# A change to a kernel

A Trainium2 kernel in raw Bass. Each change is traced through the code before it is run; then its result is given, and at the end why.

## The inputs

From the reference program:

~~~python
D_MODEL = 1024
BATCH = 1
SEQ = 512
DEPTH = 1
CHUNK = 64
N_META = 16
Q_BLOCK = 128
EPS = 1e-6
NEG_INF = -1e30
ROPE_BASE = 10000.0
FOX_HEADS = 8
FOX_HEAD_DIM = D_MODEL // (2 * FOX_HEADS)
FOX_WIDTH = FOX_HEADS * FOX_HEAD_DIM
MLA_HEADS = 8
MLA_NOPE_DIM = 64
MLA_ROPE_DIM = 32
MLA_V_DIM = D_MODEL // (2 * MLA_HEADS)
MLA_Q_RANK = D_MODEL // 4
MLA_KV_RANK = D_MODEL // 8
MLA_QK_DIM = MLA_NOPE_DIM + MLA_ROPE_DIM
MLA_WIDTH = MLA_HEADS * MLA_V_DIM
D_MIX = FOX_WIDTH + MLA_WIDTH
IN_SPLITS = (FOX_WIDTH, FOX_WIDTH, FOX_WIDTH, FOX_HEADS, FOX_WIDTH,
             MLA_Q_RANK, MLA_KV_RANK, MLA_ROPE_DIM, MLA_WIDTH)
D_IN = sum(IN_SPLITS)
CTX_LEN = 256
GRID_W = 64
D_MIX_2 = D_MODEL
HEAD_DIM = 64
ATT_HEADS = 8
ATT_KV_HEADS = 2
GQA_GROUP = ATT_HEADS // ATT_KV_HEADS
D_ATT = ATT_HEADS * HEAD_DIM
D_ATT_KV = ATT_KV_HEADS * HEAD_DIM
ATT_SCALE = HEAD_DIM ** -0.5
ROPE_THETA = 10000.0
ROPE_PAIRS = HEAD_DIM // 4
RWKV_HEADS = 8
RWKV_HEAD = 64
D_DECAY_LORA = 64
def setup_inputs(seed=0):
    out = dict(first_inputs(seed))
    for name, value in second_inputs(seed + 1).items():
        if name != "x":
            out[name + "_2"] = value
    return out
def setup_inputs(seed=0):
    import zlib
    import numpy as np
    out = dict(_drawn_inputs(seed))
    spreads = {}
    factors = {'q_norm': 4.3,
     'kv_norm': 2.828,
     'ctx_2': 4.161,
     'c_ctx_2': 3.316,
     'b_ada_2': 7.604,
     'q_gain_2': 8.0,
     'k_gain_2': 8.0,
     'decay_up_2': 8.0,
     'iclr_a0_2': 5.594,
     'iclr_up_2': 3.306,
     'k_k_2': 3.521,
     'k_a_2': 3.224,
     'lnx_g_2': 8.0,
     'lnx_b_2': 54.134,
     'ln1_b_2': 2.947,
     'ln2_b_2': 2.918}
    for name, (base, spread) in spreads.items():
        noise = np.random.default_rng([zlib.crc32(name.encode()), seed]).standard_normal(out[name].shape)
        drawn = base * np.exp(spread * noise) if base else spread * noise
        out[name] = __import__('jax').numpy.asarray(drawn.astype(out[name].dtype))
    for name, factor in factors.items():
        out[name] = (out[name] * factor).astype(out[name].dtype)
    return out
~~~

## The kernel

This version passes the check below. Parts that the changes do not touch are left out, as marked.

~~~python
from contextlib import ExitStack
import concourse.bass as bass
from concourse import mybir
F32 = mybir.dt.float32
ALU = mybir.AluOpType
ACT = mybir.ActivationFunctionType
AX = mybir.AxisListType.X
P = 128
D = 1024
KT = D // P
SEQ, META, CTX = 512, 16, 256
QT = SEQ // P
# ... lines 13 to 18 left out
RING = 4
SLOT = KT * 512
BANK = 512
# ... lines 22 to 24 left out
DECAY = 0.6065306597126334
NEG = -1e30
CONST = {}
# ... lines 28 to 35 left out
VEC = {}
# ... lines 37 to 39 left out
    VEC[_name] = (_at, _w)
# ... lines 41 to 79 left out
MAXF = (229344 - 16512) // 4 - RING * SLOT - 64
def place():
    placed, at = [], {}
# ... lines 83 to 85 left out
    for name, size, a, b in sorted(LIVES, key=order):
        off = MAXF - size if name == "xring" else 0
        for o, s in sorted((o, s) for o, s, pa, pb in placed if not (b < pa or pb < a)):
            if off + size <= o:
                break
            off = max(off, o + s)
        placed.append((off, size, a, b))
        at[name] = (off, size)
# ... lines 94 to 130 left out
def unit_list(w):
# ... lines 132 to 136 left out
    part = {"fq": (0, 512), "fk": (512, 512), "fv": (1024, 512), "fgate": (1544, 512), "cqkv": (2056, 416),
# ... lines 138 to 165 left out
def program(nc, w, out):
    at, top = place()
    with ExitStack() as ctx:
        arena = ctx.enter_context(nc.sbuf_tensor("arena", [P, top], F32))
        ring = ctx.enter_context(nc.sbuf_tensor("ring", [P, RING, SLOT], F32))
        PS = ctx.enter_context(nc.psum_tensor("PS", [P, 8 * BANK], F32))
        x1_dram = nc.dram_tensor("x1_scratch", (P, 4 * D), F32, kind="Internal").ap()
        sems = {}
        def sem(name):
            if name not in sems:
                sems[name] = ctx.enter_context(nc.semaphore(name))
            return sems[name]
# ... lines 178 to 181 left out
        def T(name, lo=0, n=None, p=(0, P)):
            off, size = at[name]
            assert lo + (size - lo if n is None else n) <= size, name
            return arena[p[0]:p[1], off + lo:off + (size if n is None else lo + n)]
        def C(name, lo=0, n=None, p=(0, P)):
            off, size = CONST[name]
            return T("const", off + lo, size - lo if n is None else n, p)
# ... lines 189 to 191 left out
        def small(n):
            small_at[0] += n
            assert small_at[0] <= 512
            return T("small", small_at[0] - n, n)
        def bank(b, lo=0, n=BANK, p=(0, P)):
            return PS[p[0]:p[1], b * BANK + lo:b * BANK + lo + n]
        def bc(ap, n):
            return ap.unsqueeze(2).broadcast_to([ap.shape[0], ap.shape[1], n])
        def rep(ap, n):
            return ap.unsqueeze(1).broadcast_to([ap.shape[0], n, ap.shape[1]])
        def unit(i):
# ... lines 203 to 206 left out
            where = ring[:, slot, :] if slot < RING else T("xring", (slot - RING) * SLOT, SLOT)
            return where.rearrange("p (k n) -> p k n", k=k)
        units = unit_list(w)
        U_UP, U_OUT, U_IN2, U_OUT2, U_EXP = 19, 21, 23, 29, 31
        st_sum, st_nmean, st_ss, st_var, st_std, st_rstd, st_nb = (small(6) for _ in range(7))
        mx, nbias, rsum, rinv = (small(32) for _ in range(4))
# ... lines 213 to 218 stand in the diff
        m8 = small(8)
        block = ctx.enter_context(nc.Block())
        phase_n = {}
# ... lines 222 to 242 left out
        def last_read(i):
            if i < U_UP:
                name, j = PROJ1_UNITS[i]
                last = (name, j) if name == "ada" else (name, max(a[2] for a in JOBS if a[1] == name))
                return sem("job_done"), [n for n, a in enumerate(JOBS) if a[1:3] == last][0] + 1
# ... lines 248 to 254 left out
            return sem("job_done"), [n for n, j in enumerate(JOBS) if j[1:3] == LAST_OF_UNIT[i]][0] + 1
        @block.sync
        def _(sp):
            sp.dma_start(T("const"), w["consts"]).then_inc(sem("const_loaded"), 16)
            sp.dma_start(T("vec"), w["vecs"]).then_inc(sem("vec_loaded"), 16)
# ... lines 260 to 276 left out
        def stats_act(act, link, tag, srcs, mean, junk):
            for i, (src, n) in enumerate(srcs):
                if mean:
                    act.wait_ge(sem("nmean_ready"), NMEANS[tag] + i + 1)
                link(act.activation(T(junk, 0, D, (0, n)), src, ACT.Square,
                                    bias=st_nmean[0:n, i:i + 1] if mean else 0.0,
# ... lines 283 to 375 left out
        def att_act(act, kind, base, scale):
            for i in range(32 + 2):
                if i < 32:
# ... lines 379 to 383 left out
                    act.activation(prob[:, g % 2, 0:n], PS[:, (g % 2) * 1024:(g % 2) * 1024 + n], ACT.Exp,
                                   bias=nbias[:, i:i + 1], scale=scale, accum_out=rsum[:, i:i + 1])\
                        .then_inc(sem("probs_ready"), 1)
                if i >= 2:
# ... lines 388 to 395 left out
                    act.activation(d, s, ACT.Copy).then_inc(sem("probT_act"), 1)
# ... lines 397 to 500 left out
        def jobs_pe(pe, phase, before=None):
# ... lines 502 to 520 left out
        vT = T("vT").rearrange("p (j t) -> p j t", t=TOK2)
        wal, gl = T("wal"), T("gl")
        def job_empty(e, is_act, name, i, s):
# ... lines 524 to 530 left out
            if name == "fk":
                for q in range(2):
                    half = (q * 64, q * 64 + 64)
# ... lines 534 to 536 left out
            if name == "ada":
                if i >= 2:
                    e.wait_ge(sem("job_done"), 1 + [n for n, j in enumerate(JOBS) if j[1:3] == ("adac", i - 2)][0])
                return copy(T("adarow", i % 2 * 512, 512), bank(A))
            if name == "adac" and i in PERM:
                half, c = (i % 2 * 64, i % 2 * 64 + 64), i // 2 * 8
# ... lines 543 to 575 left out
        def jobs_empty(e, which, phase, after=None):
# ... lines 577 to 609 left out
        hotT = T("hotT").rearrange("p (b t) -> p b t", b=2)
        xinT = T("xinT").rearrange("p (b k c) -> p b k c", b=2, k=KT)
        kkT = T("kkT").rearrange("p (j t) -> p j t", t=TOK2)
# ... lines 613 to 635 stand in the diff
            return T("scan", j * TOK2, TOK2)
        def rep2(ap, n):
            return ap.unsqueeze(1).broadcast_to([ap.shape[0], n, ap.shape[1], ap.shape[2]])
# ... lines 639 to 650 left out
        def rk_prod(j):
            return T("scan", (4 + j) * 512, 512)
        def kk_sq_all(n):
# ... lines 654 to 693 stand in the diff
            for b, t0, n in ((0, 0, 512), (1, 512, 256)):
                for j in range(4):
                    mm = pe.matmul(bank(b, 0, n, (0, 8)), C("headsum", j * 8, 8), kk_sq(j)[:, t0:t0 + n],
# ... lines 697 to 699 left out
            for j in range(4):
                if j >= 2:
                    pe.wait_ge(sem("kk_ready"), j - 1)
                for b, t0, n in ((0, 0, 512), (1, 512, 256)):
                    mm = pe.matmul(bank(4 + b if j % 2 else b, 0, n), C("headspread", j * P, P, (0, 8)),
# ... lines 705 to 769 stand in the diff
                    pe.wait_ge(sem("rw_out"), j - 1)
                A = 3 * (j % 2)
                pe.wait_ge(sem("rk_prod"), j + 1)
                pe.matmul(bank(A + 1), C("blockones"), rk_prod(j), start=True, stop=True)
                pe.matmul(bank(A + 2), T("gateup", j * P, P), gl[:, 0:512], start=True, stop=True)
                pe.wait_ge(*after("yn_ready"))
                for c in range(8):
                    for q in range(2):
                        mm = pe.matmul(bank(A, c * 64, 64, (q * 64, q * 64 + 64)),
                                       yacc[q * 64:q * 64 + 64, j, c, :], C("ident2", 0, 64, (q * 64, q * 64 + 64)),
                                       start=True, stop=True)
                mm.then_inc(sem("rw_cols"), 1)
        def experts_pe(pe):
            def gather(p):
                pe.wait_ge(sem("hot_ready"), p + 1)
                for half in range(2):
                    if p >= 1:
                        pe.wait_ge(sem("xin_dve" if half else "xin_act"), p)
# ... lines 788 to 856 left out
            for e in range(EXP + 1):
# ... lines 858 to 877 left out
                    gate_up(e, 1, u, 1)
                    u += 2
                if e >= 2 and e % 2 == 0:
# ... lines 881 to 900 stand in the diff
                dve.wait_ge(sem("p_ready"), g + 1)
# ... lines 902 to 909 stand in the diff
                                                   in0=kkT[:, :, tok:tok + 64], scalar=-1.0,
                                                   in1=by("Ee", d), op0=ALU.mult, op1=ALU.mult)
                if g >= 4:
                    for d in range(2):
                        tok = step_tok(g, d) - CTX
                        ins = dve.tensor_tensor(alrt[g % 2][:, 1, 4 * d:4 * d + 4, :], rT[:, :, tok:tok + 64],
                                                by("Ei", d), ALU.mult)
                ins.then_inc(sem("rt_ready"), 1)
# ... lines 918 to 920 left out
            add_offsets(0)
            for j in range(4):
                dve.wait_ge(sem("kk_spread"), j + 1)
# ... lines 924 to 976 stand in the diff
                    .then_inc(sem("rk_prod"), 1)
            y3 = T("yacc").rearrange("p (s n) -> p s n", n=64)
            link(dve.tensor_reduce(yst, y3, AX, ALU.add))
            link(dve.tensor_scalar(yst, yst, -1.0 / 64, None, ALU.mult))
            link(dve.tensor_tensor(y3, y3, bc(yst, 64), ALU.add))
# ... lines 982 to 987 left out
            dve.tensor_tensor(y3, y3, bc(yst, 64), ALU.mult).then_inc(stage("yn_ready"), 1)
# ... lines 989 to 991 left out
                link(dve.tensor_tensor(W["U"], vT[:, j, CTX:TOK2], bank(A + 1), ALU.mult))
                dve.wait_ge(sem("yn_affine"), j + 1)
                link(dve.tensor_tensor(rwT[:, j, :], rwT[:, j, :], W["U"], ALU.add))
                dve.tensor_tensor(rwT[:, j, :], rwT[:, j, :], bank(A + 2), ALU.mult).then_inc(sem("rw_out"), 1)
        @block.tensor
        def _(pe):
# ... lines 998 to 1090 left out
            for n in range(2):
                unit_wait(pe, U_OUT2 + n)
                for t in range(4):
                    for k in range(KT):
                        lhs = mixT2[:, k, t * P:t * P + P] if k < 4 else rwT[:, k - 4, t * P:t * P + P]
# ... lines 1096 to 1130 left out
        def _(act):
# ... lines 1132 to 1154 left out
            act.activation(lz, lz, ACT.Ln, bias=1.0).then_inc(stage("logf_ready"), 1)
# ... lines 1156 to 1175 left out
            for k in range(1, 8, 2):
                act.wait_ge(sem("mix_turned"), k + 1)
                act.activation(mixT[:, k, :], bank(k), ACT.Copy).then_inc(sem("mixT_act"), 1)
# ... lines 1179 to 1195 left out
            act.activation(wal[0:64, :], wal[0:64, :], ACT.Tanh).then_inc(sem("wal_ready"), 1)
            act.activation(gl[:, 0:512], gl[:, 0:512], ACT.Sigmoid).then_inc(sem("wal_ready"), 1)
            for t in range(6):
                act.wait_ge(sem("qk_turned"), t + 1)
                b = t % 2
                ins = act.activation(T("gkT", t * P, P), bank(b, 0, P), ACT.Copy)
                if t >= 2:
                    for gg in range(2):
                        lo = gg * 64
                        ins = act.activation(gqT[lo:lo + 64, 4 * gg:4 * gg + 4, (t - 2) * P:(t - 1) * P],
                                             bank(2 + b, 0, 512, (lo, lo + 64)).rearrange("p (j t) -> p j t", j=4),
                                             ACT.Copy)
                ins.then_inc(sem("qkT_ready"), 1)
            phase_end(act)
            att_act(act, "gqa", 64, GQA_SCALE)
# ... lines 1211 to 1243 stand in the diff
                act.wait_ge(sem("rw_cols"), j + 1)
                act.activation(rwT[:, j, :], bank(3 * (j % 2)), ACT.Identity, scale=T("vec", VEC["lnx_g"][0] + j, 1),
                               bias=T("vec", VEC["lnx_b"][0] + j, 1)).then_inc(sem("yn_affine"), 1)
            phase_end(act)
            act.dma_start(T("x2"), x1_dram).then_inc(sem("x1_back"), 16)
            act.dma_start(T("ln1"), w["ln1"].broadcast_to([P, 2 * D])).then_inc(sem("ln1_loaded"), 16)
            act.wait_ge(*after("mix2_turned"))
            act.activation(T("mixT2"), PS[:, 0:2048], ACT.Copy).then_inc(stage("mixT2_ready"), 1)
            act.wait_ge(*after("gt1_rep"))
            act.activation(T("grow"), PS[:, 0:1024], ACT.Copy).then_inc(stage("gt1_ready"), 1)
# ... lines 1254 to 1259 left out
            act.activation(T("grow2"), PS[:, 4 * BANK:6 * BANK], ACT.Copy).then_inc(stage("gt2_ready"), 1)
            act.wait_ge(*after("logits_in"))
            act.activation(T("aff"), T("aff"), ACT.Exp).then_inc(stage("aff_exp"), 1)
            phase_end(act)
            def xin_half(p):
                act.wait_ge(sem("gathered"), 2 * p + 1)
                for k in range(4):
                    ins = act.activation(xinT[:, p % 2, k, :], bank(4, k * P, P), ACT.Identity,
                                         scale=omsc[:, 16 + k:17 + k], bias=mod[:, 24 + k, 0:1])
                ins.then_inc(sem("xin_act"), 1)
            def hot_left(p):
# ... lines 1271 to 1273 left out
                act.activation(hotT[:, p % 2, :], bank(4), ACT.Copy).then_inc(sem("hotT_ready"), 1)
# ... lines 1275 to 1294 left out
            act.dma_start(T("ln2"), w["ln2"].broadcast_to([P, 2 * D])).then_inc(sem("ln2_loaded"), 16)
# ... lines 1296 to 1301 left out
        def _(dve):
            link = chain(dve, "dve_chain")
            dve.memset(T("small"), 1.0).then_inc(stage("small_clear"), 1)
# ... lines 1305 to 1322 left out
            dve.tensor_scalar(z, z, T("vec", VEC["b_f"][0], 1, (0, 8)), None, ALU.add).then_inc(stage("flog_ready"), 1)
# ... lines 1324 to 1389 left out
            def rope_q(name, i):
                dve.wait_ge(sem("slot_dve"), emptied([n for n, j in enumerate(JOBS) if j[1:3] == (name, i)][0])[1])
# ... lines 1392 to 1432 left out
            dve.wait_ge(sem("slot_act"), emptied([n for n, j in enumerate(JOBS) if j[1:3] == ("gkv", 5)][0])[1])
# ... lines 1434 to 1533 left out
            dve.tensor_tensor(aff, lg, bc(rmx, EXP), ALU.subtract).then_inc(stage("logits_in"), 1)
# ... lines 1535 to 1537 left out
            dve.tensor_tensor(aff, aff, bc(rri, EXP), ALU.mult).then_inc(stage("aff_ready"), 1)
# ... lines 1539 to 1583 left out
            def scatter_add(p):
                for t in range(4):
                    for n in range(2):
# ... lines 1587 to 1590 left out
                        to = x2[:, t, n * 512:n * 512 + 512]
                        dve.tensor_tensor(to, to, bank(6 + i % 2), ALU.add).then_inc(sem("added"), 1)
# ... lines 1593 to 1618 left out
        def _(pool):
# ... lines 1620 to 1635 left out
            pool.dma_start(T("norm_post"), w["norm_post"].broadcast_to([P, D])).then_inc(sem("npost_loaded"), 16)
# ... lines 1637 to 1642 left out
            pool.dma_start(T("gains"), w["gains"].broadcast_to([P, 128])).then_inc(sem("gains_loaded"), 16)
# ... lines 1644 to 1655 left out
            phase_end(pool)
            pool.dma_start(lora[0:64], w["decay_up_2"][0].rearrange("d k n -> k d n")).then_inc(sem("lora_loaded"), 16)
            pool.dma_start(lora[64:128], w["iclr_up_2"][0].rearrange("d k n -> k d n")).then_inc(sem("lora_loaded"), 16)
# ... lines 1659 to 1690 stand in the diff
            pool.memset(T("yacc"), 0.0)
# ... lines 1692 to 1702 stand in the diff
            pool.wait_ge(sem("gate_loaded"), 16)
            phase_end(pool)
            phase_end(pool)
# ... lines 1706 to 1730 left out
        lo, o = slice(d * 64, d * 64 + 64), n64
        before = (s < o) if d == 0 else (s > o)
# ... lines 1733 to 1735 left out
        for lv in range(6):
# ... lines 1737 to 1760 left out
        lo, n = VEC[name]
# ... lines 1762 to 1796 left out
~~~

## The check

Each version is built for the chip and then run in the instruction-level simulator with its race detector on. The run must end, and the outputs must be finite and agree with the reference within bounds. A version can fail by a data race, a semaphore race, a deadlock, NaN or inf, wrong values, a read of memory that it has not written, or a refusal by the build. The simulator fills memory that was never written with NaN and refuses most reads of bytes that still belong to an earlier tile.

## Change 1, to the kernel above

~~~diff
--- before.py
+++ after.py
@@ -213,6 +213,7 @@
         gss, gstd, grs = small(44), small(44), small(44)
         mss, mstd, mrs = small(10), small(10), small(10)
         omsc = small(32)
+        kah, kao = small(4), small(4)
         wcs = (small(8), small(8))
         yst, yvar, ystd = small(32), small(32), small(32)
         rmx, rsm, rri = small(4), small(4), small(4)
@@ -613,23 +614,33 @@
         yacc = T("yacc").rearrange("p (j c n) -> p j c n", j=4, n=64)
         lora = T("lora").rearrange("p (d n) -> p d n", d=2)
         SCAN = ("sg", "a", "P", "Ei", "Ev", "Ee", "kd", "alrt0", None, "alrt1", None, "bt", "S", "vN", "R1", "U",
-                "AT", "X", "XT", "Z", "AakT", "ArbT", "ArkT", "bkN", None)
+                "AbT", None, "X", "XT", "Z", "AakT", "ArkT", "bkN", None)
         assert len(SCAN) == N_SCAN
         W = {n: T("scan", i * 512, 512) for i, n in enumerate(SCAN) if n}
         alrt = [T("scan", SCAN.index(f"alrt{b}") * 512, 1024).rearrange("p (a s n) -> p a s n", a=2, n=64)
                 for b in range(2)]
-        bkN = T("scan", SCAN.index("bkN") * 512, 1024).rearrange("p (d a j n) -> p d a j n", d=2, a=2, n=64)
+        bkN = T("scan", SCAN.index("bkN") * 512, 1024).rearrange("p (a d m) -> p d a m", d=2, a=2)
         kkn = T("scan", SCAN.index("AakT") * 512, 2 * TOK2).rearrange("p (b t) -> p b t", b=2)
-        def hcol(d, h):
-            return d * 4 * BANK + h * 256
-        def hb(d, h):
-            return PS[:, hcol(d, h):hcol(d, h) + 256].rearrange("p (j n) -> p j n", n=64)
-        def wide(d, b):
-            return bank(4 * d + b).rearrange("p (j n) -> p j n", n=128)
+        AbT = T("scan", SCAN.index("AbT") * 512, 1024).rearrange("p (s n) -> p s n", n=128)
+        def pcol(b, d, half=0):
+            return (2 * b + d) * BANK + half * 256
+        def pair(b, half=0):
+            return PS[:, 2 * b * BANK:(2 * b + 2) * BANK].rearrange("p (d n) -> p d n", d=2)[:, :, half * 256:
+                                                                                            half * 256 + 256]
+        def pair4(b, half=0):
+            return PS[:, 2 * b * BANK:(2 * b + 2) * BANK].rearrange("p (d s n) -> p d s n", d=2, n=64)[
+                :, :, half * 4:half * 4 + 4, :]
+        def pair_wide(b, part):
+            return PS[:, 2 * b * BANK:(2 * b + 2) * BANK].rearrange("p (d s n) -> p d s n", d=2, n=128)[
+                :, :, :, part * 64:part * 64 + 64]
+        def both(name):
+            return W[name].rearrange("p (d m) -> p d m", d=2)
+        def both4(name):
+            return W[name].rearrange("p (d j n) -> p d j n", d=2, n=64)
+        def masks(name, i=0):
+            return C(name, i * 128, 128).rearrange("p (d n) -> p d n", d=2).unsqueeze(2).broadcast_to([P, 2, 4, 64])
         def by(name, d):
             return W[name][:, d * 256:d * 256 + 256].rearrange("p (j n) -> p j n", n=64)
-        def mask(name, d, i=0):
-            return rep(C(name, i * 128 + d * 64, 64), 4)
         def step_tok(g, d):
             return 64 * (g if d == 0 else (3 - g if g < 4 else 15 - g))
         def kk_sq(j):
@@ -654,40 +665,49 @@
             return T("scan", 0, n)
         def rwkv_pe(pe):
             pe.wait_ge(sem("lora_loaded"), 32)
-            def head(x, d, j, q):
-                return x[q * 64:q * 64 + 64, d * 256 + j * 64:d * 256 + j * 64 + 64]
-            def product(h, d, *pairs):
+            HOME, AWAY = 0, 1
+            def side(d, q, where):
+                return q if where == HOME or d == 0 else 1 - q
+            def op(x):
+                return lambda d, j, i: x[i * 64:i * 64 + 64, d * 256 + j * 64:d * 256 + j * 64 + 64]
+            def al_of(g):
+                return lambda d, j, i: alrt[g % 2][i * 64:i * 64 + 64, 0, 4 * d + j, :]
+            def rt_of(g):
+                return lambda d, j, i: alrt[g % 2][i * 64:i * 64 + 64, 1, 4 * d + j, :]
+            def ab_part(a):
+                return lambda d, j, i: AbT[i * 64:i * 64 + 64, 4 * d + j, a * 64:a * 64 + 64]
+            def eye(d, j, i):
+                return C("ident2", 0, 64, (i * 64, i * 64 + 64))
+            def product(b, half, to, *terms, clear="each"):
                 for j in range(4):
-                    lo = hcol(d, h) + j * 64
-                    for n, (lhs, rhs) in enumerate(pairs):
+                    for n, (lhs, rhs, at) in enumerate(terms):
                         for q in range(2):
-                            mm = pe.matmul(PS[q * 64:q * 64 + 64, lo:lo + 64], head(lhs, d, j, q), head(rhs, d, j, q),
-                                           start=(n == 0), stop=(n == len(pairs) - 1))
+                            for d in range(2):
+                                i, o = side(d, q, at), side(d, q, to)
+                                lo = pcol(b, d, half) + j * 64
+                                mm = pe.matmul(PS[o * 64:o * 64 + 64, lo:lo + 64], lhs(d, j, i), rhs(d, j, i),
+                                               start=(n == 0 and (clear == "each" or clear == "bank" and j == 0)),
+                                               stop=(n == len(terms) - 1), skip_group_check=(clear != "each"))
                 return mm
-            def turned(h, d, lhs):
-                for j in range(4):
-                    lo = hcol(d, h) + j * 64
-                    for q in range(2):
-                        mm = pe.matmul(PS[q * 64:q * 64 + 64, lo:lo + 64], lhs(j, q),
-                                       C("ident2", 0, 64, (q * 64, q * 64 + 64)), start=True, stop=True)
-                return mm
-            def two_products(b, d, lhs, g):
+            def two_products(b, lhs, g):
                 n = 2 if g >= 4 else 1
                 for j in range(4):
-                    lo = (4 * d + b) * BANK + j * 128
                     for q in range(2):
-                        mm = pe.matmul(PS[q * 64:q * 64 + 64, lo:lo + 64 * n], head(W[lhs], d, j, q),
-                                       alrt[g % 2][q * 64:q * 64 + 64, 0:n, 4 * d + j, :], start=True, stop=True)
+                        for d in range(2):
+                            o = side(d, q, AWAY)
+                            lo = (2 * b + d) * BANK + j * 128
+                            mm = pe.matmul(PS[o * 64:o * 64 + 64, lo:lo + 64 * n], op(W[lhs])(d, j, q),
+                                           alrt[g % 2][q * 64:q * 64 + 64, 0:n, 4 * d + j, :], start=True, stop=True)
                 return mm
             def lora_products(g):
                 for d in range(2):
                     tok = step_tok(g, d)
                     for j in range(4):
-                        c0, c1 = hcol(0, 6 + d) + j * 64, hcol(1, 6 + d) + j * 64
-                        pe.matmul(PS[:, c0:c0 + 64], lora[0:64, d, j * P:j * P + P], wal[0:64, tok:tok + 64],
+                        c = (4 * d + j) * 64
+                        pe.matmul(bank(6, c, 64), lora[0:64, d, j * P:j * P + P], wal[0:64, tok:tok + 64],
                                   start=True, stop=True)
-                        mm = pe.matmul(PS[:, c1:c1 + 64], lora[64:128, d, j * P:j * P + P],
-                                       wal[64:128, tok:tok + 64], start=True, stop=True)
+                        mm = pe.matmul(bank(7, c, 64), lora[64:128, d, j * P:j * P + P], wal[64:128, tok:tok + 64],
+                                       start=True, stop=True)
                 mm.then_inc(sem("lora_done"), 1)
             lora_products(0)
             pe.wait_ge(sem("kksq_ready"), 4)
@@ -705,65 +725,73 @@
                                    kkn[0:8, 1, t0:t0 + n], start=True, stop=True)
                 mm.then_inc(sem("kk_spread"), 1)
             pe.wait_ge(sem("kk_ready"), 4)
+            bN_op = op(T("scan", SCAN.index("bkN") * 512, 512))
+            kN_op = op(T("scan", SCAN.index("bkN") * 512 + 512, 512))
             for g in range(12):
                 lat = g >= 4
-                al = alrt[g % 2][:, 0].rearrange("p s n -> p (s n)")
-                rt = alrt[g % 2][:, 1].rearrange("p s n -> p (s n)")
                 pe.wait_ge(sem("rt_ready"), g + 1)
                 pe.wait_ge(sem("eb_ready"), g + 1)
-                for d in range(2):
-                    two_products(0, d, "bt", g).then_inc(sem("ab_done"), 1)
-                    product(4, d, (al, W["bt"]))
-                    tok = step_tok(g, d)
-                    turned(5, d, lambda j, q: vT[q * 64:q * 64 + 64, j, tok:tok + 64]).then_inc(sem("an_done"), 1)
-                    two_products(1, d, "kd", g).then_inc(sem("ak_done"), 1)
+                two_products(0, "bt", g).then_inc(sem("ab_done"), 1)
+                product(2, 0, AWAY, (al_of(g), op(W["bt"]), HOME))
+                product(2, 1, AWAY, (lambda d, j, i: vT[i * 64:i * 64 + 64, j, step_tok(g, d):step_tok(g, d) + 64], eye,
+                                     HOME)).then_inc(sem("an_done"), 1)
                 pe.wait_ge(sem("z_in"), g + 1)
-                for d in range(2):
-                    if g:
-                        pe.wait_ge(sem("s_ready"), 2 * g + d - 1)
-                    turned(6, d, lambda j, q: head(W["bt"], d, j, q))
-                    turned(7, d, lambda j, q: head(W["kd"], d, j, q)).then_inc(sem("rows_done"), 1)
-                for d in range(2):
-                    pe.wait_ge(sem("rows_ready"), 2 * g + d + 1)
-                    pe.wait_ge(sem("ak_ready"), 2 * g + d + 1)
-                    product(6, d, (al, W["S"]), (W["AakT"], W["vN"])).then_inc(sem("r1_done"), 1)
+                if g > 4:
+                    pe.wait_ge(sem("y_added"), 2 * (g - 4))
+                product(3, 0, AWAY, (op(W["bt"]), eye, HOME))
+                product(3, 1, AWAY, (op(W["kd"]), eye, HOME)).then_inc(sem("rows_done"), 1)
+                if g:
+                    pe.wait_ge(sem("s_summed"), g)
+                two_products(1, "kd", g).then_inc(sem("ak_done"), 1)
+                pe.wait_ge(sem("x0_ready"), g + 1)
+                pe.wait_ge(sem("vn_ready"), g + 1)
+                product(2, 0, HOME, (op(W["X"]), eye, AWAY), clear="bank").then_inc(sem("xt_done"), 1)
+                pe.wait_ge(sem("at_ready"), g + 1)
                 for lv in range(1, 6):
-                    for d in range(2):
-                        if lv == 1:
-                            pe.wait_ge(sem("x_started"), 2 * g + d + 1)
+                    if lv > 1:
+                        pe.wait_ge(sem("x_ready"), 4 * g + lv - 1)
+                    product(0, 0, HOME, (ab_part(0), op(W["X"]), AWAY)).then_inc(sem("z_done"), 1)
+                    if lv == 1:
+                        if g < 11:
+                            pe.wait_ge(sem("rows_ready"), 2 * g + 2)
+                            lora_products(g + 1)
+                        pe.wait_ge(sem("ak_ready"), g + 1)
+                        pe.wait_ge(sem("xt_ready"), 6 * g + 1)
+                        product(1, 0, AWAY, (op(W["XT"]), eye, HOME), clear="bank")
+                    if lv == 2:
+                        if g < 11:
+                            pe.wait_ge(sem("z_in"), g + 2)
                         else:
-                            pe.wait_ge(sem("x_ready"), 8 * g + 2 * lv + d - 3)
-                        product(0, d, (W["AT"], W["X"])).then_inc(sem("z_done"), 1)
-                    if lv == 1:
-                        pe.wait_ge(sem("r1_ready"), 2 * g + 2)
-                        if g < 11:
-                            lora_products(g + 1)
-                    for d in range(2):
-                        pe.wait_ge(sem("z_ready"), 10 * g + 2 * lv + d - 1)
-                        if lv > 1:
-                            pe.wait_ge(sem("xt_ready"), 10 * g + 2 * lv + d - 3)
-                        if lv < 5:
-                            product(2, d, (W["XT"], W["Z"]))
-                        product(4, d, (W["Z"], W["XT"])).then_inc(sem("dx_done"), 1)
-                if g < 11:
-                    pe.wait_ge(sem("z_in"), g + 2)
-                for d in range(2):
-                    pe.wait_ge(sem("xt_ready"), 10 * g + 9 + d)
-                    product(6, d, (W["XT"], W["R1"])).then_inc(sem("u_done"), 1)
-                for d in range(2):
-                    pe.wait_ge(sem("u_ready"), 2 * g + d + 1)
-                    bN = bkN[:, :, 0].rearrange("p d j n -> p d (j n)")
-                    kN = bkN[:, :, 1].rearrange("p d j n -> p d (j n)")
-                    if lat:
-                        product(7, d, (rt, W["S"]), (W["ArkT"], W["vN"]), (W["ArbT"], W["U"]))
-                    for j in range(4):
-                        lo = hcol(d, 6) + j * 64
-                        for n, (lhs, rhs) in enumerate(((kN, W["vN"]), (bN, W["U"]))):
-                            for q in range(2):
-                                mm = pe.matmul(PS[q * 64:q * 64 + 64, lo:lo + 64],
-                                               lhs[q * 64:q * 64 + 64, d, j * 64:j * 64 + 64], head(rhs, d, j, q),
-                                               start=(n == 0), stop=(n == 1))
-                    mm.then_inc(sem("ds_done"), 1)
+                            pe.wait_ge(sem("rows_ready"), 2 * g + 2)
+                        product(3, 0, HOME, (op(W["AakT"]), op(W["vN"]), AWAY), clear="bank")\
+                            .then_inc(sem("r1_begun"), 1)
+                    if lv == 3:
+                        pe.wait_ge(sem("r1_begun"), g + 1)
+                        if g:
+                            pe.wait_ge(sem("s_ready"), g)
+                        product(3, 0, HOME, (al_of(g), op(W["S"]), HOME), clear="no").then_inc(sem("r1_done"), 1)
+                    if lv == 5:
+                        product(1, 1, HOME, (kN_op, op(W["vN"]), AWAY), clear="bank")
+                        if lat:
+                            pe.wait_ge(sem("r1_ready"), g + 1)
+                            product(3, 1, HOME, (rt_of(g), op(W["S"]), HOME), clear="bank")
+                    pe.wait_ge(sem("z_ready"), 5 * g + lv)
+                    pe.wait_ge(sem("xt_ready"), 6 * g + lv)
+                    if lv < 5:
+                        product(1, 0, AWAY, (op(W["XT"]), op(W["Z"]), HOME), clear="no")\
+                            .then_inc(sem("x_done"), 1)
+                    product(2, 0, HOME, (op(W["Z"]), op(W["XT"]), HOME), clear="no")\
+                        .then_inc(sem("xt_done"), 1)
+                pe.wait_ge(sem("xt_ready"), 6 * g + 6)
+                pe.wait_ge(sem("r1_ready"), g + 1)
+                product(0, 1, AWAY, (op(W["XT"]), op(W["R1"]), HOME)).then_inc(sem("u_done"), 1)
+                if lat:
+                    product(3, 1, HOME, (op(W["ArkT"]), op(W["vN"]), AWAY), clear="no")
+                    pe.wait_ge(sem("arb_ready"), g - 3)
+                pe.wait_ge(sem("u_ready"), g + 1)
+                product(1, 1, HOME, (bN_op, op(W["U"]), AWAY), clear="no").then_inc(sem("ds_done"), 1)
+                if lat:
+                    product(3, 1, HOME, (ab_part(1), op(W["U"]), AWAY), clear="no").then_inc(sem("y_done_scan"), 1)
             pe.wait_ge(sem("gate_loaded"), 16)
             for j in range(4):
                 if j >= 2:
@@ -881,20 +909,25 @@
                     scatter(e // 2 - 1)
         def rwkv_dve(dve, link):
             kk_k = VEC["k_k"][0]
+            ka = T("vec", VEC["k_a"][0], 4)
+            dve.tensor_scalar(kah, ka, 0.5, None, ALU.mult)
+            dve.tensor_scalar(kao, ka, -0.5, 1.0, ALU.mult, ALU.add).then_inc(sem("ka_ready"), 1)
             for j in range(4):
                 link(dve.tensor_scalar(kkT[:, j, :], kT[:, j, :], T("vec", kk_k + j, 1), None, ALU.mult))
                 dve.tensor_tensor(kk_sq(j), kkT[:, j, :], kkT[:, j, :], ALU.mult).then_inc(sem("kksq_ready"), 1)
             def add_offsets(g):
                 dve.wait_ge(sem("lora_done"), g + 1)
-                for d in range(2):
-                    dve.tensor_tensor(by("sg", d), hb(0, 6 + d), bc(T("vec", VEC["w0"][0] + 4 * d, 4), 64), ALU.add)
-                    ins = dve.tensor_tensor(by("a", d), hb(1, 6 + d), bc(T("vec", VEC["a0"][0] + 4 * d, 4), 64), ALU.add)
+                for name, b, off in (("a", 7, "a0"), ("sg", 6, "w0")):
+                    ins = dve.tensor_tensor(W[name].rearrange("p (s n) -> p s n", n=64),
+                                            bank(b).rearrange("p (s n) -> p s n", n=64), bc(T("vec", VEC[off][0], 8), 64),
+                                            ALU.add)
                 ins.then_inc(sem("z_in"), 1)
             def running_sums(g):
-                dve.wait_ge(sem("tanh_done"), g + 1)
+                dve.wait_ge(sem("sg_tanh"), g + 1)
                 dve.tensor_scalar(W["sg"], W["sg"], 0.5, 0.5, ALU.mult, ALU.add).then_inc(sem("sg_ready"), 1)
                 dve.wait_ge(sem("sg_ready"), g + 1)
                 dve.tensor_tensor_scan(W["P"][:, 0:256], C("seg", 0, 256), W["sg"][:, 0:256], 0.0, ALU.mult, ALU.add)
+            def other_sums(g):
                 dve.tensor_tensor_scan(W["P"][:, 256:512][:, ::-1], C("seg", 256, 256)[:, ::-1],
                                        W["sg"][:, 256:512][:, ::-1], 0.0, ALU.mult, ALU.add)\
                     .then_inc(sem("p_ready"), 1)
@@ -902,8 +935,6 @@
                 dve.tensor_tensor(W["Ee"], W["P"], W["sg"], ALU.subtract).then_inc(sem("ex_ready"), 1)
             def decayed(g):
                 dve.wait_ge(sem("e_ready"), g + 1)
-                if g >= 2:
-                    dve.wait_ge(sem("ds_done"), 2 * (g - 1))
                 for d in range(2):
                     tok = step_tok(g, d)
                     ins = dve.scalar_tensor_tensor(out=alrt[g % 2][:, 0, 4 * d:4 * d + 4, :],
@@ -924,53 +955,48 @@
                 A = 4 * (j % 2) * BANK
                 dve.tensor_tensor(kkT[:, j, :], kkT[:, j, :], PS[:, A:A + 768], ALU.mult).then_inc(sem("kk_ready"), 1)
             running_sums(0)
+            other_sums(0)
             decayed(0)
             dve.wait_ge(sem("state_clear"), 1)
             for g in range(12):
                 lat = g >= 4
-                for d in range(2):
-                    dve.wait_ge(sem("at_ready"), 2 * g + d + 1)
-                    dve.tensor_tensor(by("XT", d), wide(d, 0)[:, :, 0:64], mask("level", d), ALU.mult)
-                    if lat:
-                        dve.tensor_tensor(by("ArbT", d), wide(d, 0)[:, :, 64:128], mask("incl", d), ALU.mult)
-                    dve.wait_ge(sem("an_done"), 2 * g + d + 1)
-                    dve.tensor_tensor(by("X", d), hb(d, 4), mask("pair0", d), ALU.mult).then_inc(sem("x0_ready"), 1)
-                    dve.wait_ge(sem("ak_done"), 2 * g + d + 1)
-                    ins = dve.tensor_tensor(by("AakT", d), wide(d, 1)[:, :, 0:64], mask("strict", d), ALU.mult)
-                    if lat:
-                        ins = dve.tensor_tensor(by("ArkT", d), wide(d, 1)[:, :, 64:128], mask("incl", d), ALU.mult)
-                    ins.then_inc(sem("ak_ready"), 1)
+                dve.wait_ge(sem("an_done"), g + 1)
+                dve.tensor_tensor(both4("X"), pair4(2), masks("pair0"), ALU.mult).then_inc(sem("x0_masked"), 1)
+                dve.wait_ge(sem("x0_masked"), g + 1)
+                x = W["X"].rearrange("p (s n) -> p s n", n=64)
+                dve.tensor_tensor(x, x, rep(C("ident2"), 8), ALU.add).then_inc(sem("x0_ready"), 1)
+                dve.wait_ge(sem("ak_done"), g + 1)
+                ins = dve.tensor_tensor(both4("AakT"), pair_wide(1, 0), masks("strict"), ALU.mult)
+                if lat:
+                    ins = dve.tensor_tensor(both4("ArkT"), pair_wide(1, 1), masks("incl"), ALU.mult)
+                ins.then_inc(sem("ak_ready"), 1)
                 for lv in range(1, 6):
+                    dve.wait_ge(sem("z_done"), 5 * g + lv)
+                    dve.tensor_tensor(both4("Z"), pair4(0), masks("levelT", lv), ALU.mult).then_inc(sem("z_ready"), 1)
+                    if g < 11:
+                        if lv == 1:
+                            add_offsets(g + 1)
+                        if lv == 2:
+                            running_sums(g + 1)
+                        if lv == 3:
+                            other_sums(g + 1)
+                        if lv == 5:
+                            decayed(g + 1)
+                dve.wait_ge(sem("ds_done"), g + 1)
+                dve.tensor_tensor(both("S"), both("S"), pair(1, 1), ALU.add).then_inc(sem("s_summed"), 1)
+                dve.wait_ge(sem("s_summed"), g + 1)
+                dve.wait_ge(sem("wc_ready"), g + 1)
+                st = W["S"].rearrange("p (s n) -> p s n", n=64)
+                dve.tensor_tensor(st, st, bc(wcs[g % 2], 64), ALU.mult).then_inc(sem("s_ready"), 1)
+                if lat:
+                    dve.wait_ge(sem("y_done_scan"), g - 3)
                     for d in range(2):
-                        dve.wait_ge(sem("z_done"), 10 * g + 2 * lv + d - 1)
-                        dve.tensor_tensor(by("Z", d), hb(d, 0), mask("levelT", d, lv), ALU.mult)\
-                            .then_inc(sem("z_ready"), 1)
-                    if g < 11 and lv == 1:
-                        add_offsets(g + 1)
-                    if g < 11 and lv == 2:
-                        running_sums(g + 1)
-                    if g < 11 and lv == 3:
-                        decayed(g + 1)
-                    for d in range(2):
-                        dve.wait_ge(sem("dx_done"), 10 * g + 2 * lv + d - 1)
-                        if lv < 5:
-                            dve.tensor_tensor(by("X", d), by("X", d), hb(d, 2), ALU.add)\
-                                .then_inc(sem("x_ready"), 1)
-                        dve.tensor_tensor(by("XT", d), by("XT", d), hb(d, 4), ALU.add)\
-                            .then_inc(sem("xt_ready"), 1)
-                for d in range(2):
-                    dve.wait_ge(sem("ds_done"), 2 * g + d + 1)
-                    dve.tensor_tensor(by("S", d), by("S", d), hb(d, 6), ALU.add).then_inc(sem("s_summed"), 1)
-                    if lat:
                         if g > 4 or d:
                             dve.wait_ge(sem("y_added"), 2 * (g - 4) + d)
                         y = yacc[:, :, (step_tok(g, d) - CTX) // 64, :]
-                        dve.tensor_tensor(y, y, hb(d, 7), ALU.add).then_inc(sem("y_added"), 1)
-                    dve.wait_ge(sem("s_summed"), 2 * g + d + 1)
-                    dve.wait_ge(sem("wc_ready"), g + 1)
-                    dve.tensor_tensor(by("S", d), by("S", d), bc(wcs[g % 2][:, 4 * d:4 * d + 4], 64),
-                                      ALU.mult).then_inc(sem("s_ready"), 1)
-            dve.wait_ge(sem("s_ready"), 24)
+                        dve.tensor_tensor(y, y, PS[:, pcol(3, d, 1):pcol(3, d, 1) + 256]
+                                          .rearrange("p (j n) -> p j n", n=64), ALU.add).then_inc(sem("y_added"), 1)
+            dve.wait_ge(sem("s_ready"), 12)
             for j in range(4):
                 dve.scalar_tensor_tensor(out=rk_prod(j), in0=rT[:, j, :], scalar=T("vec", VEC["r_k"][0] + j, 1),
                                          in1=kT[:, j, CTX:TOK2], op0=ALU.mult, op1=ALU.mult)\
@@ -1211,33 +1237,63 @@
             phase_end(act)
             act.wait_ge(*after("kksum_done"))
             act.activation(kkn[0:8, 0, :], PS[0:8, 0:768], ACT.Sqrt).then_inc(stage("kkroot"), 1)
-            def exponentials(g):
+            def rates(g):
                 act.wait_ge(sem("z_in"), g + 1)
-                act.activation(W["a"], W["a"], ACT.Tanh, scale=0.5)
-                act.activation(W["sg"], W["sg"], ACT.Tanh, scale=0.5).then_inc(sem("tanh_done"), 1)
+                if g:
+                    act.wait_ge(sem("wc_ready"), g)
+                act.activation(W["sg"], W["sg"], ACT.Tanh, scale=0.5).then_inc(sem("sg_tanh"), 1)
+                act.activation(W["a"], W["a"], ACT.Tanh, scale=0.5).then_inc(sem("a_tanh"), 1)
+            def key_factors(g):
+                act.wait_ge(sem("a_tanh"), g + 1)
+                for j in range(4):
+                    ins = act.activation(both4("kd")[:, :, j, :], both4("a")[:, :, j, :], ACT.Identity,
+                                         scale=kah[:, j:j + 1], bias=kao[:, j:j + 1])
+                ins.then_inc(sem("kf_ready"), 1)
+            def decays(g):
                 act.wait_ge(sem("p_ready"), g + 1)
-                act.activation(W["Ei"], W["P"], ACT.Exp, scale=-DECAY)
-                act.activation(W["Ev"], W["P"], ACT.Exp, scale=DECAY)
+                act.activation(W["Ev"], W["P"], ACT.Exp, scale=DECAY).then_inc(sem("ev_ready"), 1)
+                act.activation(W["Ei"], W["P"], ACT.Exp, scale=-DECAY).then_inc(sem("ei_ready"), 1)
+            def decays_before(g):
                 act.wait_ge(sem("ex_ready"), g + 1)
                 act.activation(W["Ee"], W["Ee"], ACT.Exp, scale=-DECAY).then_inc(sem("e_ready"), 1)
-            exponentials(0)
+            act.wait_ge(sem("ka_ready"), 1)
+            rates(0)
+            key_factors(0)
+            decays(0)
+            decays_before(0)
             for g in range(12):
+                n = 128 if g >= 4 else 64
+                act.wait_ge(sem("ab_done"), g + 1)
+                act.activation(AbT[:, :, 0:n], PS[:, 0:2 * BANK].rearrange("p (s n) -> p s n", n=128)[:, :, 0:n],
+                               ACT.Copy).then_inc(sem("at_ready"), 1)
+                act.wait_ge(sem("x0_masked"), g + 1)
+                act.activation(both("vN"), pair(2, 1), ACT.Copy).then_inc(sem("vn_ready"), 1)
+                act.wait_ge(sem("rows_done"), g + 1)
                 for d in range(2):
-                    act.wait_ge(sem("ab_done"), 2 * g + d + 1)
-                    act.activation(by("AT", d), wide(d, 0)[:, :, 0:64], ACT.Copy).then_inc(sem("at_ready"), 1)
-                for d in range(2):
-                    act.wait_ge(sem("rows_done"), 2 * g + d + 1)
-                    act.activation(bkN[:, d], bank(4 * d + 3).rearrange("p (a j n) -> p a j n", a=2, n=64), ACT.Copy)
-                    act.wait_ge(sem("x0_ready"), 2 * g + d + 1)
-                    act.activation(by("vN", d), hb(d, 5), ACT.Copy).then_inc(sem("rows_ready"), 1)
-                for d in range(2):
-                    act.wait_ge(sem("r1_done"), 2 * g + d + 1)
-                    act.activation(by("R1", d), hb(d, 6), ACT.Copy).then_inc(sem("r1_ready"), 1)
-                if g < 11:
-                    exponentials(g + 1)
-                for d in range(2):
-                    act.wait_ge(sem("u_done"), 2 * g + d + 1)
-                    act.activation(by("U", d), hb(d, 6), ACT.Copy).then_inc(sem("u_ready"), 1)
+                    act.activation(bkN[:, d], bank(6 + d).rearrange("p (a m) -> p a m", a=2), ACT.Copy)\
+                        .then_inc(sem("rows_ready"), 1)
+                    if d == 0:
+                        act.wait_ge(sem("xt_done"), 6 * g + 1)
+                        act.activation(both("XT"), pair(2, 0), ACT.Copy).then_inc(sem("xt_ready"), 1)
+                for lv in range(1, 6):
+                    if lv < 5:
+                        act.wait_ge(sem("x_done"), 4 * g + lv)
+                        act.activation(both("X"), pair(1, 0), ACT.Copy).then_inc(sem("x_ready"), 1)
+                    act.wait_ge(sem("xt_done"), 6 * g + lv + 1)
+                    act.activation(both("XT"), pair(2, 0), ACT.Copy).then_inc(sem("xt_ready"), 1)
+                    if lv == 1 and g < 11:
+                        rates(g + 1)
+                    if lv == 2 and g < 11:
+                        key_factors(g + 1)
+                    if lv == 3:
+                        act.wait_ge(sem("r1_done"), g + 1)
+                        act.activation(both("R1"), pair(3, 0), ACT.Copy).then_inc(sem("r1_ready"), 1)
+                        if g < 11:
+                            decays(g + 1)
+                    if lv == 4 and g < 11:
+                        decays_before(g + 1)
+                act.wait_ge(sem("u_done"), g + 1)
+                act.activation(both("U"), pair(0, 1), ACT.Copy).then_inc(sem("u_ready"), 1)
             act.wait_ge(*after("yvar_ready"))
             act.activation(ystd, yvar, ACT.Sqrt).then_inc(stage("ystd_ready"), 1)
             for j in range(4):
@@ -1659,32 +1715,25 @@
             pool.dma_start(T("gateup"), w["gate_up_2"][0]).then_inc(sem("gate_loaded"), 16)
             ka = T("vec", VEC["k_a"][0], 4)
             def factors(g):
-                pool.wait_ge(sem("tanh_done"), g + 1)
-                pool.tensor_scalar(W["a"], W["a"], 0.5, 0.5, ALU.mult, ALU.add).then_inc(sem("pool_chain"), 1)
-                pool.wait_ge(sem("pool_chain"), 4 * g + 1)
-                if g:
-                    pool.wait_ge(sem("rows_done"), 2 * g)
+                pool.wait_ge(sem("a_tanh"), g + 1)
+                pool.tensor_scalar(W["bt"], W["a"], 0.5, 0.5, ALU.mult, ALU.add).then_inc(sem("pool_chain"), 1)
+                pool.wait_ge(sem("pool_chain"), 3 * g + 1)
                 if g == 0:
                     pool.wait_ge(sem("kk_ready"), 4)
                 for d in range(2):
                     tok = step_tok(g, d)
-                    pool.tensor_tensor(by("bt", d), kkT[:, :, tok:tok + 64], by("a", d), ALU.mult)
-                pool.tensor_scalar(W["kd"], W["a"], 1.0, None, ALU.subtract).then_inc(sem("pool_chain"), 1)
-                pool.wait_ge(sem("pool_chain"), 4 * g + 2)
-                for d in range(2):
-                    ins = pool.tensor_tensor(by("kd", d), by("kd", d), bc(ka, 64), ALU.mult)
+                    ins = pool.tensor_tensor(by("bt", d), by("bt", d), kkT[:, :, tok:tok + 64], ALU.mult)
                 ins.then_inc(sem("pool_chain"), 1)
-                pool.wait_ge(sem("pool_chain"), 4 * g + 3)
-                pool.tensor_scalar(W["kd"], W["kd"], 1.0, None, ALU.add).then_inc(sem("pool_chain"), 1)
-                pool.wait_ge(sem("pool_chain"), 4 * g + 4)
+                pool.wait_ge(sem("kf_ready"), g + 1)
                 for d in range(2):
                     tok = step_tok(g, d)
                     ins = pool.tensor_tensor(by("kd", d), by("kd", d), kT[:, :, tok:tok + 64], ALU.mult)
-                ins.then_inc(sem("kd_ready"), 1)
-                pool.wait_ge(sem("kd_ready"), g + 1)
-                pool.wait_ge(sem("e_ready"), g + 1)
+                ins.then_inc(sem("pool_chain"), 1)
+                pool.wait_ge(sem("ev_ready"), g + 1)
+                pool.wait_ge(sem("pool_chain"), 3 * g + 3)
                 pool.tensor_tensor(W["bt"], W["bt"], W["Ev"], ALU.mult)
                 pool.tensor_tensor(W["kd"], W["kd"], W["Ev"], ALU.mult).then_inc(sem("eb_ready"), 1)
+                pool.wait_ge(sem("ei_ready"), g + 1)
                 for d in range(2):
                     ins = pool.tensor_copy(wcs[g % 2][:, 4 * d:4 * d + 4], by("Ei", d)[:, :, 63 if d == 0 else 0])
                 ins.then_inc(sem("wc_ready"), 1)
@@ -1692,11 +1741,10 @@
             pool.memset(W["S"], 0.0).then_inc(sem("state_clear"), 1)
             factors(0)
             for g in range(12):
-                for d in range(2):
-                    pool.wait_ge(sem("x0_ready"), 2 * g + d + 1)
-                    pool.tensor_tensor(by("X", d), by("X", d), rep(C("ident2"), 4), ALU.add)
-                    pool.tensor_tensor(by("XT", d), by("XT", d), rep(C("ident2"), 4), ALU.add)\
-                        .then_inc(sem("x_started"), 1)
+                if g >= 4:
+                    pool.wait_ge(sem("at_ready"), g + 1)
+                    arb = AbT.rearrange("p (d j) n -> p d j n", d=2)[:, :, :, 64:128]
+                    pool.tensor_tensor(arb, arb, masks("incl"), ALU.mult).then_inc(sem("arb_ready"), 1)
                 if g < 11:
                     factors(g + 1)
             pool.wait_ge(sem("lora_loaded"), 32)
~~~

### Trace

1. The hunks, in order.
- `kah, kao`: 8 more columns of `small`.
- `SCAN`: `AT` and `ArbT` become a 1024-wide `AbT`; the views change to `pair`, `both` and `masks`, and `bkN` is now `(a d m)`.
- PE: `product` with HOME/AWAY halves and a `clear` mode; lora moves to banks 6 and 7; new step order and semaphores `r1_begun`, `x_done`, `xt_done`, `y_done_scan`.
- DVE: `ka_ready`, split sums, `x0_masked`, one S update per step, and the y add moved last.
- ACT: `rates`, `key_factors`, `decays`, copies of X and XT from PSUM.
- Pool: shorter `factors`, masks `arb` in place.

2. Space. `small`: 42+128+132+30+32+8+16+96+12+8 = 504, under `assert small_at[0] <= 512`, counting the printed calls. `SCAN` has AbT at 16-17, X 18, XT 19, Z 20, AakT 21, ArkT 22, bkN 23-24, which makes 25 as before. `kkn` covers slots 21-23. It is last read by the spread matmuls, and PE passes `kk_ready` 4 before any step, so AakT and bkN come later.

3. Is `bkN` addressed consistently? Memory is `(a d m)`: bN is the first 512 and kN the next 512, and `op` indexes `d*256 + j*64` inside each. ACT writes `bkN[:, d]` as [a, m] from bank 6+d, whose halves are the turned bt and kd. The two agree.

4. Partition halves for d=1. bt, kd, al, rt and S are HOME; Ab, X, vN, bN, kN, AakT, ArkT and U are AWAY; XT, Z and R1 are HOME. Every product takes both operands from one `i`: `(ab_part(0), X, AWAY)` gives Z at HOME, `(XT, R1, HOME)` gives U at AWAY, and `(bN_op, U, AWAY)` gives S at HOME. The algebra holds, given masks equal in both halves as the old per-head use implies.

5. Could two row tiles meet in one bank and quadrant? The Trainium skill's PSUM page says that raises a collision. For d=1 most products map row i to 1-i. The exceptions are al·S, rt·S and Z·XT, which map i to i. Before al·S stands `wait_ge(sem("r1_begun"), g + 1)`. Before Z·XT stands `xt_ready` 6g+lv, which follows completion of the opposite mapping. Between rt·S and ArkT·vN stands `xt_ready` 6g+6, raised after a later matmul. Closed.

6. Accumulation bits. `clear="bank"` starts only at j=0, for both q and d, clearing a whole bank over the written quadrants; j=1..3 then overwrite. X in pair 1 finishes at lv=4, and PE waits `x_ready` 4g+4 before `product(1, 1, ..., clear="bank")`. R1 is copied (`r1_ready`) before rt·S clears banks 6 and 7. XT in banks 4 and 5 meets no other start until the next step. No partial sum loses its bits.

7. Counts at g=0, 5 and 11. `xt_done` gives 6 per step: at g=5, waits run 31 to 36. `z_done` gives 5, `x_done` 4, `rows_ready` 2. `y_added` before rows at g=5 needs 2, which step 4 supplies; at g=11 it needs 14, supplied by step 10. `arb_ready` and `y_done_scan` reach g-3 = 8 at g=11. ACT takes bank 6, then waits `xt_done` 6g+1. PE reaches that from `x0_ready`, `vn_ready` and `s_summed` g, all issued earlier. No cycle appears.

8. Bank sharing between engines. vN is read after `x0_masked`, so ACT and DVE do not share banks 4 and 5. PE waits `vn_ready` before writing XT there. Lora writes banks 6 and 7 after `rows_ready` 2g+2, and R1 after `z_in` g+2. `two_products(1)` waits `s_summed`. Closed.

9. Reuse in SBUF. `decayed` lost its `ds_done` wait. At step g it writes `alrt[(g+1)%2]`, last read in step g-1; DVE waited `ds_done` g at the end of that step, and PE issues al and rt products before that increment and completes in order. bt is rewritten after `a_tanh` g+2, which follows `xt_done` 6g+2, past every read of bt. kd is rewritten by `key_factors(g+1)` after `x_done` 4g+2, past both reads. `a` is rewritten after `z_done` 5g+1, behind `eb_ready`. `Ei` is protected by `wc_ready` in `rates`.

10. Key factor: the old value is 1+(a-1)·ka with a = 0.5t+0.5, so 0.5·ka·t + 1-0.5·ka, exactly `kah` and `kao`. ACT waits `ka_ready`. Operands are legal: one PSUM input per DVE instruction, and Pool touches only SBUF.

11. The tail on DVE. Before the change, for each d, the y add came ahead of the S multiply that raises `s_ready`, and `dve.wait_ge(sem("s_ready"), 24)` after the loop therefore implied that the last y add had finished. Now `s_ready` is raised first, and the y adds follow it. Does anything else wait for the last one?

12. At g=11, `s_ready` reaches 12. Then for d=0, `y_added` is waited to 14 and becomes 15. For d=1 it is waited to 15, and the add on token 256, chunk 0, makes it 16. After the loop comes `dve.wait_ge(sem("s_ready"), 12)`, met already by an instruction older than both adds. Four `rk_prod` instructions follow, none waited for on DVE. Then `link(dve.tensor_reduce(yst, y3, AX, ALU.add))` reads all of yacc, chunk 0 included. `y_added` 16 is waited for nowhere in the printed lines: PE's largest is 14.

13. Does DVE order cover it? The Trainium skill's Vector page says the drain does not make a same-engine read after write safe, and wants a semaphore, though one intervening operation removed the staleness measured there. Four intervening operations make wrong silicon values unlikely, but no semaphore orders the pair. The body of `chain` is left out; it receives the already issued reduce, and no visible line passes it `y_added`. The kernel guards such same-engine pairs elsewhere, as with `x0_masked` and `s_summed`.

14. Forecast. Layout, algebra, counts, banks and buffer reuse close. One access stands open on every schedule: the final DVE y add (`y_added` 16) against the `tensor_reduce` of yacc, whose ordering moved away with `s_ready`. The race detector is expected to report this read after write on yacc. The remaining doubt is whether it treats Vector queue order as enough.

Verdict before the run: it fails with a data race (chance of passing: 22 in 100).

### Result

The version failed with a data race.

~~~text
RaceCondition: Single-core race (core 0)
READ(arena) without proper synchronization with prior op WRITE(arena) which is DVE instruction #921, but this READ is only synchronized with DVE instructions through #920.
Prior Instruction I-14791 : DVE TensorTensor wait:S[y_added]>=15 out=[dt.float32@arena_set+4128:[[36760, 128], [512, 4], [1, 64]]] in=[dt.float32@arena_set+4128:[[36760, 128], [512, 4], [1, 64]], dt.float32@PS_set+3840:[[4096, 128], [1, 256]]] op=AluOpType.add  update:S[y_added]++1
Current Instruction I-14797 : DVE TensorReduce out=[dt.float32@arena_set+3782:[[36760, 128], [1, 32]]] in=[dt.float32@arena_set+4128:[[36760, 128], [64, 32], [1, 64]]] op=AluOpType.add axis=AxisListType.X  update:S[dve_chain]++1
~~~

## Trying a fix

Steps 11 to 13 found this fault. The READ of arena at +4128 is the `tensor_reduce` of yacc, and DVE instruction #921, waiting `y_added` at 15, is the d=1 add at g=11. The reduce lacks a wait for `y_added` 16; one beside the `s_ready` 12 wait supplies it.

~~~diff
--- before.py
+++ after.py
@@ -998,4 +998,5 @@
                                           .rearrange("p (j n) -> p j n", n=64), ALU.add).then_inc(sem("y_added"), 1)
             dve.wait_ge(sem("s_ready"), 12)
+            dve.wait_ge(sem("y_added"), 16)
             for j in range(4):
                 dve.scalar_tensor_tensor(out=rk_prod(j), in0=rT[:, j, :], scalar=T("vec", VEC["r_k"][0] + j, 1),
~~~

Eight steps with two adds each raise `y_added` to exactly 16, and both last adds are issued before the new wait, so it is reachable and orders the whole of yacc before `tensor_reduce`. No space or other count changes. The message shows the run stopping only after the scan, so the remaining risk is a fault in the tail or wrong values from the new products, which the first fault could have hidden. Chance of passing: 86 in 100.

The patched version passed the check.

The run confirms that one wait for `y_added` 16 clears the race and that no other fault lay behind it under this check; the patched version was not run on a chip. The patch cures the fault and keeps all of the change. Where it stands, it also holds back the four `rk_prod` instructions until the last y add has finished, though they neither read nor write yacc. The code also allows the wait just before `tensor_reduce`; no run tested that place.

## Why change 1 failed

The deciding rule is that an instruction's semaphore vouches for that instruction and what was ordered before it, not for later work on the same engine. The Trainium skill's Vector page adds that the drain does not make a same-engine read after write safe. Before the change, each y add was issued ahead of the S multiply that raised `s_ready`, so the wait for 24 also covered the last add.

On a chip, four `rk_prod` instructions stand between writer and reader. The Vector page measured that one intervening DVE operation removed the stale read in the cases it tried, so harm is unlikely (not run).

The trace in hindsight. The forecast was right, by the right cause, and steps 11 to 13 decided it. Recounted, these hold: `small` 504, 25 scan slots, `xt_done` 31 to 36 at g=5, and token 256 at g=11 for d=1. The largest printed waits for `y_added` were 15 on DVE and 14 on PE.

The first result settles step 14's doubt: the detector does not take Vector queue order as enough, even with four operations between. It also settles the left-out body of `chain` in step 13: it supplied no wait for `y_added`. Step 4 rested on masks alike in both halves, whose contents are left out; the patched version, whose outputs agree with the reference, bears that out. The trace named no second fault, and the run of the patched version showed none.

To carry over. When a change moves work on one engine past the semaphore increment that a later wait relies on, check that the wait still covers the moved write, and compare the final count of its own semaphore with the largest value anyone waits for. For a DVE write to SBUF such as this y add, a count that nobody waits for is not by itself a fault; it is one where a later access to the same bytes has no other wait or explicit drain that covers the write.
